# A change to a kernel

A Trainium2 kernel in Tile. Each change is traced through the code before it is run; then its result is given, and at the end why.

## The inputs

From the reference program:

~~~python
D_MODEL = 1024
BATCH = 1
SEQ = 1024
DEPTH = 1
GRID_W = 64
CTX_LEN = 256
D_BRANCH = D_MODEL // 2
NA_HEAD_DIM = 64
NA_HEADS = D_BRANCH // NA_HEAD_DIM
WIN_ROWS = 8
WIN_COLS = 16
Q_COLS = 16
BAND_COLS = min(Q_COLS + WIN_COLS, GRID_W)
SHORT_CONV_W = 3
CONF_CONV_W = 31
N_BRANCH = 3
EPS = 1e-6
NEG_INF = -1e30
A_Q = 0 * D_BRANCH
A_K = 1 * D_BRANCH
A_V = 2 * D_BRANCH
A_Z = 3 * D_BRANCH
B_B = 4 * D_BRANCH
B_C = 5 * D_BRANCH
B_V = 6 * D_BRANCH
B_Z = 7 * D_BRANCH
C_GLU = 8 * D_BRANCH
C_Z = 10 * D_BRANCH
GATES = 11 * D_BRANCH
D_IN = GATES + N_BRANCH * D_MODEL
kernel_name = 'hybrid_na_shortconv_conformer_dit'
_drawn_inputs = setup_inputs
def setup_inputs(seed: int = 0) -> dict:
    key = jax.random.key(seed)
    ks = jax.random.split(key, 20)
    def nrm(k, shape, scale):
        return jax.random.normal(k, shape, jnp.float32) * scale
    return {
        'x': nrm(ks[0], (BATCH, SEQ, D_MODEL), 1.0),
        'c': nrm(ks[1], (BATCH, D_MODEL), 1.0),
        'ctx': nrm(ks[2], (BATCH, CTX_LEN, D_MODEL), 1.0),
        'c_ctx': nrm(ks[3], (D_MODEL,), 1.0),
        'norm_g': 1.0 + nrm(ks[4], (DEPTH, D_MODEL), 0.05),
        'w_ada': nrm(ks[5], (DEPTH, D_MODEL, 3 * D_MODEL), D_MODEL ** -0.5),
        'b_ada': nrm(ks[6], (DEPTH, 3 * D_MODEL), 0.02),
        'w_in': nrm(ks[7], (DEPTH, D_MODEL, D_IN), D_MODEL ** -0.5),
        'q_norm_g': 1.0 + nrm(ks[8], (DEPTH, NA_HEAD_DIM), 0.05),
        'k_norm_g': 1.0 + nrm(ks[9], (DEPTH, NA_HEAD_DIM), 0.05),
        'rpb': nrm(ks[10], (DEPTH, NA_HEADS, 2 * WIN_ROWS - 1, 2 * WIN_COLS - 1), 0.1),
        'conv_short_w': nrm(ks[11], (DEPTH, SHORT_CONV_W, D_BRANCH), SHORT_CONV_W ** -0.5),
        'conv_conf_w': nrm(ks[12], (DEPTH, CONF_CONV_W, D_BRANCH), CONF_CONV_W ** -0.5),
        'conv_conf_b': nrm(ks[13], (DEPTH, D_BRANCH), 0.02),
        'ln_conf_g': 1.0 + nrm(ks[14], (DEPTH, D_BRANCH), 0.05),
        'ln_conf_b': nrm(ks[15], (DEPTH, D_BRANCH), 0.02),
        'w_out_a': nrm(ks[16], (DEPTH, D_BRANCH, D_MODEL), D_BRANCH ** -0.5),
        'w_out_b': nrm(ks[17], (DEPTH, D_BRANCH, D_MODEL), D_BRANCH ** -0.5),
        'w_out_c': nrm(ks[18], (DEPTH, D_BRANCH, D_MODEL), D_BRANCH ** -0.5),
        'w_o': nrm(ks[19], (DEPTH, D_MODEL, D_MODEL), D_MODEL ** -0.5),
    }
def setup_inputs(seed=0):
    import zlib
    import numpy as np
    out = dict(_drawn_inputs(seed))
    spreads = {}
    factors = {'ctx': 3.369,
     'q_norm_g': 8.0,
     'k_norm_g': 8.0,
     'rpb': 49.503,
     'conv_conf_b': 8.0,
     'ln_conf_g': 7.172,
     'ln_conf_b': 27.228}
    for name, (base, spread) in spreads.items():
        noise = np.random.default_rng([zlib.crc32(name.encode()), seed]).standard_normal(out[name].shape)
        drawn = base * np.exp(spread * noise) if base else spread * noise
        out[name] = __import__('jax').numpy.asarray(drawn.astype(out[name].dtype))
    for name, factor in factors.items():
        out[name] = (out[name] * factor).astype(out[name].dtype)
    return out
~~~

## The kernel

This version passes the check below. Parts that the changes do not touch are left out, as marked.

~~~python
from contextlib import ExitStack
import concourse.bass as bass
import concourse.tile as tile
from concourse import mybir
from concourse._compat import with_exitstack
from concourse.masks import make_identity
F32 = mybir.dt.float32
F32R = mybir.dt.float32r
BF16 = mybir.dt.bfloat16
AF = mybir.ActivationFunctionType
ALU = mybir.AluOpType
AX = mybir.AxisListType
PSUM = bass.MemoryType.PSUM
DRAM = bass.MemoryType.DRAM
P = 128
D = 1024
KT = 8
S = 1024
L = 256
EPS = 1e-6
HD = 64
IMG_W = 48
TYPE_OFF = (0, 288, 672)
MASK_N = 960
MASK_PAD = 1024
WARM = 10
NT = 2
ROWS = 14
LAG = 3
EARLY = 6
RAW1 = 6
CTX_AT = (8, 3, 3, 3)
LO_POOL, LO_POOL2, W_POOL = (7,), (4, 5, 6, 7), (0, 1, 2, 4, 5, 6)
CTX_ROWS = {0: 1, 1: 2, 2: 3, 3: 4, 4: 5, 5: 6, 6: 7, 7: 7}
@with_exitstack
def tile_hybrid(ctx: ExitStack, tc, x, xT, cx, cond, crow, ng, w_ada, b_ada, wqkv, wz,
# ... lines 37 to 39 left out
    cst = ctx.enter_context(tc.tile_pool(name="cst", bufs=1))
    hctx = ExitStack()
    hp_pool = hctx.enter_context(tc.tile_pool(name="hT", bufs=1))
    edge = ctx.enter_context(tc.tile_pool(name="edge", bufs=1, side="right"))
    edge.tile([P, 32], F32, name="edge")
    rp = ctx.enter_context(tc.tile_pool(name="rp", bufs=6, side="right"))
    wctx = ExitStack()
    wp = wctx.enter_context(tc.tile_pool(name="w", bufs=9, side="right"))
    dram = ctx.enter_context(tc.tile_pool(name="dram", bufs=1, space=DRAM))
    mctx = ExitStack()
    ps_m = mctx.enter_context(tc.tile_pool(name="ps_m", bufs=2, space=PSUM))
    ps_q = mctx.enter_context(tc.tile_pool(name="ps_q", bufs=1, space=PSUM))
    cst.tile([P, 56], F32, name="pad0")
    ident = cst.tile([P, P], F32, name="ident")
    make_identity(nc, ident)
    ones = cst.tile([P, P], F32, name="ones")
    pool.memset(ones, 1.0)
    half_neg = cst.tile([P, 8], F32, name="half_neg")
    pool.memset(half_neg, -0.5)
    def const(src, shape, name):
        t = cst.tile(shape, F32, name=name)
        nc.sync.dma_start(t, src)
        return t
    def rsqrt_mean(dst, ss, n, k):
        pool.tensor_scalar(out=dst, in0=ss, scalar1=1.0 / n, scalar2=EPS, op0=ALU.mult, op1=ALU.add)
        pool.tensor_tensor(out=dst, in0=dst, in1=half_neg[:, :k], op=ALU.pow)
    def split_chunk(src, n, lo_eng, raw=None):
        wp = state["wp"]
        if raw is None:
            raw = wp.tile([P, 384], F32, tag="wr", name="wr", bufs=3)
            nc.sync.dma_start(raw[:, :n], src)
        hi = wp.tile([P, 384], F32R, tag="wh", name="wh")
        act.copy(hi[:, :n], raw[:, :n])
        lo = wp.tile([P, 384], F32R, tag="wl", name="wl")
        state["lo"] = lo_eng.tensor_tensor(out=lo[:, :n], in0=raw[:, :n], in1=hi[:, :n].bitcast(F32), op=ALU.subtract)
        return hi, lo
    def load_w(src, kts, lo_eng):
        parts = []
        for k0 in range(0, kts, 3):
            n = min(3, kts - k0)
            hi, lo = split_chunk(src[:, k0 * P : (k0 + n) * P], n * P, lo_eng)
            for i in range(n):
                parts.append((hi[:, i * P : (i + 1) * P], lo[:, i * P : (i + 1) * P]))
        return parts
    def mm3(ps, terms):
        n = len(terms)
        for i, (ah, al, bh, bl) in enumerate(terms):
            pe.matmul(ps, ah, bh, start=i == 0, stop=False)
            pe.matmul(ps, ah, bl, start=False, stop=False)
            pe.matmul(ps, al, bh, start=False, stop=i == n - 1)
    def qkv_weights(hp):
        return [split_chunk(wqkv[hp, :, k * 384 : (k + 1) * 384], 384, (dve, pool)[k % 2]) for k in range(KT)]
    vd = [dram.tile([S, P], F32, name=f"vd{i}") for i in range(4)]
    yad = [dram.tile([P, S], F32, name=f"yad{i}") for i in range(4)]
    ud = [dram.tile([P, S], F32, name=f"ud{i}") for i in range(4)]
    zad = [dram.tile([P, S], F32, name=f"zad{i}") for i in range(4)]
    zbd = [dram.tile([P, S], F32, name=f"zbd{i}") for i in range(4)]
    ysd = [[[dram.tile([P, S], F32, name=f"ysd{n}{i}{h}") for h in range(2)] for i in range(4)] for n in range(2)]
    zcd = [dram.tile([P, S], F32, name=f"zcd{i}") for i in range(4)]
    cvd = [dram.tile([P, S], F32, name=f"cvd{i}") for i in range(4)]
    gd = [dram.tile([P, S], F32, name=f"gd{i}") for i in range(3 * KT)]
    td = [[dram.tile([P, 512], F32, name=f"td{i}{j}") for j in range(4)] for i in range(4)]
    ZA, BG, CG, BV, BZ, CA, CGL, CZ, GT = 0, 4, 8, 12, 16, 20, 24, 28, 32
    B512 = [slice(0, 512), slice(512, 1024)]
    state = {"wp": wp}
    qg8 = cst.tile([P, 1], F32, name="qg8")
    kgn = cst.tile([P, 1], F32, name="kgn")
    def qkv(hp, w=None, cts=None, first=(), psc=None, mid=None):
        w = w or qkv_weights(hp)
        qT = a1.tile([P, S], F32, tag="qT", name="qT")
        kT = a1.tile([P, 8, P], F32, tag="kT", name="kT")
        kcT = a1.tile([P, L], F32, tag="kcT", name="kcT")
        tms = []
        def image(ts):
            for t in ts:
# ... lines 115 to 117 left out
                else:
                    ps = ps_m.tile([P, 512], F32, tag="m", name="ps")
                    mm3(ps[:, :384], [(hcols(0, k, sl), hcols(1, k, sl), w[k][0], w[k][1]) for k in range(KT)])
                tm = a1.tile([P, 256], F32, tag="tm", name="tm", bufs=5)
                raw = a1.tile([P, 384], F32, tag="raw", name="raw", bufs=3)
# ... lines 123 to 126 left out
                if t % 4 == 3:
                    hf = t // 4
                    ps = ps_q.tile([P, 512], F32, tag="q", name="psq")
# ... lines 130 to 133 left out
                    ps = ps_q.tile([P, 512], F32, tag="q", name="psk")
# ... lines 135 to 139 left out
        def values():
            vb = a1.tile([P, 8, P], F32, tag="vb", name="vb")
            vsrc = vd[hp].rearrange("(r j c) d -> j r c d", r=16, j=8, c=8)
            for j in range(8):
                nc.sync.dma_start(vb[:, j, :], vsrc[j])
            return vb
        def context():
            if not state["vc"]:
                a1.tile([P, 2 * L], F32R, tag="cht", name="cht", bufs=4)
            state["vc"] = 1
            vc = [a1.tile([P, 2, P], F32R, tag=f"vc{h}", name="vc") for h in range(2)]
            pc = psc or [ps_m.tile([P, 512], F32, tag="m", name="psc"), ps_q.tile([P, 512], F32, tag="q", name="psc")]
            for k in range(KT):
                if cts:
                    cht = cts[k // 2][:, k % 2]
                else:
                    cht = a1.tile([P, 2 * L], F32R, tag="cht", name="cht", bufs=4)
# ... lines 157 to 164 left out
            pst_ = ps_q.tile([P, 512], F32, tag="q", name="pskc")
            for t in range(2):
                tm = a1.tile([P, 256], F32, tag="tm", name="tmc", bufs=5)
                raw = a1.tile([P, 384], F32, tag="raw", name="rawc", bufs=3)
# ... lines 169 to 188 left out
        state[hp] = (qT, kT, kcT, vb, vc)
    def norm(ps, dst, n):
        sq = a1.tile([P, 256], F32, tag="sqh", name="sqh", bufs=1)
        act.activation(sq[:, : n * HD], ps, AF.Square)
        ss = cst.tile([P, 4], F32, tag="ssh", name="ssh", bufs=3)
        dve.tensor_reduce(out=ss[:, :n], in_=sq[:, : n * HD].rearrange("p (h d) -> p h d", d=HD), axis=AX.X, op=ALU.add)
        rsqrt_mean(ss[:, :n], ss[:, :n], HD, n)
        dve.tensor_tensor(out=dst.rearrange("p (h d) -> p h d", d=HD), in0=ps.rearrange("p (h d) -> p h d", d=HD),
                          in1=ss[:, :n].rearrange("p (h o) -> p h o", o=1).broadcast_to([P, n, HD]), op=ALU.mult)
    hlf = [[hp_pool.tile([P, 2, 512], F32R, name=f"ha{k}") for k in range(KT)]]
    def hcols(part, k, sl):
        o = sl.start // 512
        return hlf[o][k][:, part, sl.start - o * 512 : sl.stop - o * 512]
    chd = dram.tile([KT, P, 2 * L], F32, name="chd")
    def tmp(name="tmp"):
        return rp.tile([P, 512], F32, tag="tmp", name=name)
    a1ctx = ExitStack()
    a1 = a1ctx.enter_context(tc.tile_pool(name="a1", bufs=1))
    A_t = cst.tile([P, KT, 2], F32, name="A_t")
    state["vc"] = 0
    B_t = cst.tile([P, KT, 2], F32, name="B_t")
    def glu(i, load=None):
        for _ in glu_steps(i, load):
            pass
    def glu_steps(i, load=None):
# ... lines 214 to 216 left out
        for b in range(2):
            ps = ps_m.tile([P, 512], F32, tag="m", name="gps")
# ... lines 219 to 224 left out
        for b in range(2):
            ps = ps_m.tile([P, 512], F32, tag="m", name="aps")
# ... lines 227 to 229 left out
    with tc.tile_pool(name="st", bufs=1) as st, tc.tile_pool(name="ps_t", bufs=1, space=PSUM) as pst:
        zr = rp.tile([P, 512], F32R, tag="tmp", name="zr")
        dve.tensor_copy(zr, half_neg[:, 0:1].broadcast_to([P, 512]))
        warm = pst.tile([P, 512], F32, tag="t", name="warm", bufs=NT)
        for i in range(WARM):
            pe.matmul(warm, zr[:, :P], zr, start=True, stop=True)
        def row4k(name, dt=F32):
            return st.tile([P, D], dt, tag="row", name=name, bufs=ROWS)
        def four(t):
            return t.rearrange("p (a b n) -> p a b n", a=2, b=2)
        def two(t):
            return t.rearrange("p (a n) -> p a n", a=2)
        cond_t = const(cond, [P, KT, 2], "cond_t")
        sig = cst.tile([P, KT, 2], F32, name="sig")
        act.activation(sig, cond_t, AF.Sigmoid)
        dve.tensor_tensor(out=cond_t, in0=cond_t, in1=sig, op=ALU.mult)
        def silu_rows(i):
            r = row4k("sc1") if i else st.tile([P, D], F32, name="sc")
            for h in range(2):
                ps = pst.tile([P, 512], F32, tag="t", name="c_ps", bufs=NT)
                for k in range(4):
                    pe.transpose(out=ps[:, k * P : k * P + P], in_=cond_t[:, 4 * h + k, i : i + 1].broadcast_to([P, P]), identity=ident)
                if i:
                    act.copy(r[:, B512[h]], ps)
                else:
                    dve.tensor_copy(r[:, B512[h]], ps)
            return four(r)
        def load_w_ada(k):
            ws = []
            for j in (1, 0):
                w = four(hp_pool.tile([P, D], F32, tag=f"hb{7 - 2 * k - j}", name="wada") if 2 * k + j < EARLY else row4k("wada"))
                nc.sync.dma_start(w, four(w_ada[j, k]))
                ws.append(w)
            return ws
        def load_x(src, t, x_):
            nc.sync.dma_start(x_, four(src[t * P : (t + 1) * P, :]))
            return x_
        def normed(xt, eng=dve):
            sq = st.tile([P, 2, 2, 256], BF16, tag="sq", name="sq")
            ss = st.tile([P, 1], F32, tag="ss", name="ss", bufs=2)
            act.activation(sq, xt, AF.Square, accum_out=ss)
            rs = st.tile([P, 1], F32, tag="rs", name="rs", bufs=2)
            rsqrt_mean(rs, ss, D, 1)
            eng.tensor_scalar(out=xt, in0=xt, scalar1=rs, scalar2=None, op0=ALU.mult)
            return xt
        def modulated(k, tiles, i, hi, lo, on=act, sub=dve):
            n = len(tiles) * P
            pt = pst.tile([P, 512], F32, tag="t", name="xT_ps", bufs=NT)
# ... lines 278 to 281 left out
            xh = st.tile([P, 512], F32, tag="xh", name="xh", bufs=3)
# ... lines 283 to 290 left out
        b1 = cst.tile([P, KT], F32, name="b1")
        pool.tensor_scalar(out=b1, in0=b_t[:, 8:16], scalar1=1.0, scalar2=None, op0=ALU.add)
        x0 = [load_x(x, t, four(a1.tile([P, D], F32, tag=("qT", "kT", "vb")[t], name="xt")) if t < 3 else four(row4k("xt"))) for t in range(4)]
        wa = [load_w_ada(0)]
        scx = silu_rows(1)
        first = [ps_m.tile([P, 512], F32, tag="m", name="ps") for t in range(2)]
        first += [pst.tile([P, 512], F32, tag="k", name="ps", bufs=3) for t in range(3)]
        first.append(ps_q.tile([P, 512], F32, tag="q", name="ps"))
        dx = st.tile([P, KT, 2], F32, name="dx")
        w0 = []
        def image_ada(k):
            junk = st.tile([P, 2, 2, 256], BF16, tag="junk", name="junk", bufs=1)
            da = st.tile([P, 2], F32, tag="da", name="da", bufs=2)
            for j in range(2):
                dve.scalar_tensor_tensor(out=junk, in0=wa[k][j], scalar=1.0, in1=sc, op0=ALU.mult, op1=ALU.mult,
                                         accum_out=da[:, j : j + 1])
            dve.tensor_scalar(out=A_t[:, k, 0:1], in0=da[:, 0:1], scalar1=b1[:, k : k + 1], scalar2=ng_t[:, k : k + 1], op0=ALU.add, op1=ALU.mult)
            state["ada"] = dve.tensor_scalar(out=B_t[:, k, 0:1], in0=da[:, 1:2], scalar1=b_t[:, k : k + 1], scalar2=None, op0=ALU.add)
        def ctx_ada(i):
            k, j = i // 2, i % 2
            w, d = wa[k][j], dx[:, k, j : j + 1]
            if i not in CTX_ROWS:
                junk = st.tile([P, 2, 2, 256], BF16, tag="junk", name="junk", bufs=1)
                dve.scalar_tensor_tensor(out=junk, in0=w, scalar=1.0, in1=scx, op0=ALU.mult, op1=ALU.mult, accum_out=d)
            else:
                pool.tensor_tensor(out=w, in0=w, in1=scx, op=ALU.mult)
                sq = st.tile([P, 2, 2, 256], BF16, tag="sq", name="sq")
                act.activation(sq, w, AF.Identity, accum_out=d)
# ... lines 319 to 322 left out
        def outer(k, ts):
            for t in ts:
                o, sl = first[t][:, :384], slice(t * P, t * P + P)
                pe.matmul(o, hcols(0, k, sl), w0[k][0], start=k == 0, stop=False)
                pe.matmul(o, hcols(0, k, sl), w0[k][1], start=False, stop=False)
                pe.matmul(o, hcols(1, k, sl), w0[k][0], start=False, stop=k == KT - 1)
        hlf.append([])
        def second(k):
            hlf[1].append(hp_pool.tile([P, 2, 512], F32R, tag=f"hb{k}", name=f"hb{k}"))
            modulated(k, x1, 0, hcols(0, k, slice(512, 768)), hcols(1, k, slice(512, 768)), act, (dve, pool)[k in LO_POOL2])
            outer(k, (4, 5))
# ... lines 334 to 361 left out
        def rest_image():
            x1 = [normed(load_x(x, t, four(row4k("xt")))) for t in (6, 7)]
            for k in range(KT):
                modulated(k, x1, 0, hcols(0, k, slice(768, S)), hcols(1, k, slice(768, S)), (act, dve)[k % 4 > 0])
# ... lines 366 to 371 left out
        def load_rows(src):
            hi, lo = row4k("ghi", F32R), row4k("glo", F32R)
            for o in range(0, D, 384):
                sl = slice(o, min(o + 384, D))
                raw = wp.tile([P, 384], F32, tag="wr", name="wr", bufs=3)
                n = sl.stop - o
                nc.sync.dma_start(raw[:, :n], src[:, sl])
                act.copy(hi[:, sl], raw[:, :n])
                dve.tensor_tensor(out=lo[:, sl], in0=raw[:, :n], in1=hi[:, sl].bitcast(F32), op=ALU.subtract)
            return [(hi[:, k * P : k * P + P], lo[:, k * P : k * P + P]) for k in range(KT)]
        def context_h():
            for k in range(0, KT, 2):
                c = two(row4k("ch0", F32R))
                for i in range(2):
                    modulated(k + i, xc, 1, c[:, i, :L], c[:, i, L:], dve, pool)
                nc.sync.dma_start(chd[k : k + 2].rearrange("k p n -> p k n"), c.bitcast(F32))
                ch0.append(c)
        def middle():
            g = glu_steps(0, load_rows)
            for c in (0, 1, 0):
                context_h() if c else next(g, None)
# ... lines 393 to 397 left out
        qkv(0, w0, ch0, first, [pst.tile([P, 512], F32, tag="k", name="psc", bufs=3) for _ in range(2)], middle)
        w1 = [split_chunk(wqkv[1, :, k * 384 : k * 384 + 384], 384, (dve, pool)[k % 2], w1raw[k] if k < RAW1 else None)
              for k in range(KT)]
    with tc.tile_pool(name="at", bufs=1, reuse_waits="tile") as at, \
            tc.tile_pool(name="ps_s", bufs=1, space=PSUM) as ps_s, \
            tc.tile_pool(name="ps_p", bufs=2, space=PSUM) as ps_p:
        mk = []
        mka = at.tile([P, 2, MASK_PAD], BF16, name="mka")
# ... lines 406 to 414 left out
        for h in range(2):
            t = at.tile([P, S], F32R, name=f"qlz{h}")
# ... lines 417 to 419 left out
        for i in range(4):
            t = at.tile([P, 768], F32, name=f"pbuf{i}")
# ... lines 422 to 424 left out
        def stacks(hp, h):
# ... lines 426 to 428 left out
            qd = at.tile([P, S], F32R, tag=f"qd{h}", name="qd")
            ql = qlz[h]
            ks = at.tile([P, 8, P], F32R, tag=f"ks{h}", name="ks")
            kc = at.tile([P, L], F32R, tag=f"kc{h}", name="kc")
            vs = at.tile([P, 8, P], F32R, tag=f"vs{h}", name="vs")
# ... lines 434 to 443 left out
        def attend(hp):
            ya = at.tile([P, 16, 64], F32, tag="ya", name="ya", bufs=1)
            for h in range(2):
# ... lines 447 to 451 left out
                for hf in range(2):
                    v = at.tile([P, 12, IMG_W], F32, tag="vimg", name="vimg", bufs=2)
                    nc.sync.dma_start(v, rpbs[head, :, 4 - 4 * hf : 16 - 4 * hf])
                    vt.append(v)
                for cb in range(4):
# ... lines 457 to 461 left out
                    for hf in range(2):
                        bias = at.tile([P, 384], F32, tag="bias", name="bias", bufs=3)
# ... lines 464 to 467 left out
                        sl = ps_s.tile([P, 512], F32, tag="sl", name="sl")
                        sc = ps_s.tile([P, 512], F32, tag="sc", name="sc")
# ... lines 470 to 476 left out
                        mn = cst.tile([P, 4], F32, tag="mn", name="mn", bufs=4)
# ... lines 478 to 490 left out
                    py = ps_s.tile([P, 512], F32, tag="py", name="py")
                    for g in range(0, n + 2, 2):
                        m = min(2, n + 2 - g)
                        pp = ps_p.tile([P, 512], F32, tag="pp", name="pp")
# ... lines 495 to 499 left out
                        ph = at.tile([P, 512], F32R, tag="ph", name="ph", bufs=3)
                        act.copy(ph[:, : m * 256], pp[:, : m * 256])
                        plo = at.tile([P, 512], F32R, tag="plo", name="plo", bufs=3)
                        dve.tensor_tensor(out=plo[:, : m * 256], in0=pp[:, : m * 256], in1=ph[:, : m * 256].bitcast(F32), op=ALU.subtract)
                        for c in range(m):
                            a = chunks[g + c][1]
                            cs_ = slice(c * 256, c * 256 + 256)
                            pe.matmul(py[:, :256], a, ph[:, cs_], start=g + c == 0, stop=False)
                            state["py"] = pe.matmul(py[:, :256], a, plo[:, cs_], start=False, stop=g + c == n + 1)
                    yl = at.tile([P, 256], F32, tag="yl", name="yl", bufs=2)
                    act.copy(yl[hs], py[os, :256])
                    dve.tensor_tensor(out=ya[hs, :, cb * 16 : cb * 16 + 16],
                                      in0=py[hs, :256].rearrange("p (r c) -> p r c", c=16),
                                      in1=yl[hs].rearrange("p (r c) -> p r c", c=16), op=ALU.add)
            nc.sync.dma_start(yad[hp], ya.rearrange("p r c -> p (r c)"))
        def plain(ct, dst, gate=False):
            w = load_w(wz[ct], KT, pool)
            for b in range(2):
                ps = ps_m.tile([P, 512], F32, tag="m", name="zaps")
                mm3(ps, [(w[k][0], w[k][1], hcols(0, k, B512[b]), hcols(1, k, B512[b])) for k in range(KT)])
                t = tmp("flt")
                act.activation(t, ps, AF.Sigmoid)
                if not gate:
                    dve.tensor_tensor(out=t, in0=ps, in1=t, op=ALU.mult)
                nc.sync.dma_start(dst[:, B512[b]], t)
        def h_sums(j):
            def whole(o, k):
                t = tmp("hsum")
                pool.tensor_tensor(out=t, in0=hlf[o][k][:, 0].bitcast(F32), in1=hlf[o][k][:, 1].bitcast(F32), op=ALU.add)
                return t
            def less(i, a, b):
                pool.tensor_tensor(out=b, in0=a, in1=b, op=ALU.subtract)
                nc.sync.dma_start(td[i][j], b)
            t1, b12 = whole(0, j), whole(1, j)
            less(0, b12, t1)
            b22 = whole(1, 4 + j)
            less(2, b22, b12)
            less(1, b22, t1)
            b21 = whole(0, 4 + j)
            less(3, b21, t1)
        for hp in range(4):
            attend(hp)
            if hp < 3:
                qkv(hp + 1, w1 if hp == 0 else None)
            if hp < 3:
                with tc.issue_after(state["bias"].ins):
                    for j in ((0,), (1, 2), (3,))[hp]:
                        h_sums(j)
# ... lines 548 to 554 left out
    sp = sctx.enter_context(tc.tile_pool(name="sp", bufs=1, reuse_waits="tile"))
# ... lines 556 to 558 left out
    def s512(name, tag="s", bufs=5, dt=F32):
        return sp.tile([P, 512], dt, tag=tag, name=name, bufs=bufs)
    def split(hi, lo, src, eng):
        act.copy(hi, src)
        eng.tensor_tensor(out=lo, in0=src, in1=hi.bitcast(F32), op=ALU.subtract)
    def sub(eng, dst, a, b):
        eng.tensor_tensor(out=dst, in0=a, in1=b, op=ALU.subtract)
    def pair(t):
        return t[:, 0], t[:, 1]
    B11 = [pair(hlf[0][j]) for j in range(4)]
    B21 = [pair(hlf[0][4 + j]) for j in range(4)]
    B22 = [pair(hlf[1][4 + j]) for j in range(4)]
    T = [[pair(sp.tile([P, 2, 512], F32R, name=f"T{i}_{j}")) for j in range(4)] for i in (1, 2, 3)]
    T4 = [pair(hlf[1][j]) for j in range(4)]
    def load_t(blocks, i):
        for j in range(4):
            hi, lo = blocks[j]
            nc.sync.dma_start(lo.bitcast(F32), td[i][j])
            split(hi, lo, lo.bitcast(F32), dve)
    for i in (1, 0, 2):
        load_t(T[i], i)
    with tc.issue_after(state["py"].ins):
        for i in (6, 7):
            plain(GT + 2 * KT + i, gd[2 * KT + i], True)
    mctx.close()
    wctx.close()
    gctx = ExitStack()
    wq = gctx.enter_context(tc.tile_pool(name="wq", bufs=1, side="right", reuse_waits="tile"))
    ps_g = gctx.enter_context(tc.tile_pool(name="ps_g", bufs=6, space=PSUM, reuse_waits="tile"))
    ps_c = gctx.enter_context(tc.tile_pool(name="ps_c", bufs=1, space=PSUM, reuse_waits="tile"))
    def bank(name):
        return ps_g.tile([P, 512], F32, tag="g", name=name)
    def conv_steps():
        for i in range(4):
            u = sp.tile([P, 1056], F32, tag="upad", name="upad", bufs=2)
# ... lines 594 to 596 left out
            acc = [ps_c.tile([P, 512], F32, tag=f"cv{b}", name="cv") for b in range(2)]
            for j in range(31):
                for b in range(2):
                    src = u[:, j + b * 512 : j + b * 512 + 512]
                    if j == 0:
                        dve.tensor_scalar(out=acc[b], in0=src, scalar1=cf_t[:, i, 0:1], scalar2=None, op0=ALU.mult)
                    else:
                        dve.scalar_tensor_tensor(out=acc[b], in0=src, scalar=cf_t[:, i, j : j + 1], in1=acc[b], op0=ALU.mult, op1=ALU.add)
                yield
            for b in range(2):
                y = ev("cvo")
                act.activation(y, acc[b], AF.Identity, bias=cfb_t[:, i : i + 1])
                nc.sync.dma_start(cvd[i][:, B512[b]], y)
    conv = conv_steps()
    def conv_step(n):
        for _ in range(n):
            next(conv, None)
    def wsplit(src, eng):
        hi = wq.tile([P, 512], F32R, tag="wh", name="wh", bufs=8)
        lo = wq.tile([P, 512], F32R, tag="wl", name="wl", bufs=8)
        split(hi, lo, src, eng)
        return hi, lo
    def product(ps, w, blocks, first, last):
        for j in range(4):
            ks = slice(j * P, j * P + P)
            wh, wl = w[0][:, ks], w[1][:, ks]
            bh, bl = blocks[j]
            pe.matmul(ps, wh, bh, start=first and j == 0, stop=False, skip_group_check=True)
            pe.matmul(ps, wh, bl, start=False, stop=False, skip_group_check=True)
            pe.matmul(ps, wl, bh, start=False, stop=last and j == 3, skip_group_check=True)
    def add(ps, t, name):
        o = tmp(name)
        dve.tensor_tensor(out=o, in0=ps, in1=t, op=ALU.add)
        return o
    def ev(name):
        return sp.tile([P, 512], F32, tag="ev", name=name, bufs=4)
    def group(ct0, ct1, use0, use1, few=pool):
        raw = []
        for ct in (ct0, ct1):
            r = wq.tile([P, D], F32, tag="wr", name="wr", bufs=3)
            nc.sync.dma_start(r, wz[ct])
            raw += [r[:, :512], r[:, 512:]]
        a11, a12, a21, a22 = raw
        s1, s2, s3, s4 = (s512(f"s{i}") for i in (1, 2, 3, 4))
        a = bank("ga")
        product(a, wsplit(a11, pool), B11, True, True)
        p1 = ev("p1")
        act.copy(p1, a)
        pool.tensor_tensor(out=s1, in0=a21, in1=a22, op=ALU.add)
        sub(pool, s2, s1, a11)
        f = bank("gf")
        product(f, wsplit(s2, pool), T[1], True, True)
        u2 = ev("u2")
        dve.tensor_tensor(out=u2, in0=f, in1=p1, op=ALU.add)
        yield
        c = bank("gc")
        product(c, wsplit(s1, pool), T[0], True, True)
        v = ev("v")
        dve.tensor_tensor(out=v, in0=c, in1=u2, op=ALU.add)
        sub(pool, s3, a11, a21)
        d = bank("gd")
        product(d, wsplit(s3, pool), T[2], True, True)
        use1(1, add(d, v, "c22"))
        conv_step(4)
        product(a, wsplit(a12, pool), B21, False, True)
        use0(0, a)
        sub(few, s4, a12, s2)
        e = bank("ge")
        product(e, wsplit(s4, dve), B22, True, True)
        use0(1, add(e, v, "c12"))
        yield
        product(d, wsplit(a22, few), T4, False, True)
        use1(0, add(d, u2, "c21"))
        conv_step(3)
    def last_two(cts, uses):
        raw, sums = [], []
        for n, (ct0, ct1) in enumerate(cts):
            r = []
            for ct in (ct0, ct1):
                t = sp.tile([P, S], F32, tag="y", name="wry", bufs=2) if n else wq.tile([P, D], F32, tag="wr", name="wr", bufs=3)
                nc.sync.dma_start(t, wz[ct])
                r += [t[:, :512], t[:, 512:]]
            raw.append(r)
        two = range(2)
        def s_(n, a, b, op, name):
            t = s512(name)
            pool.tensor_tensor(out=t, in0=a, in1=b, op=op)
            return t
        x, y, z, d, a = ([None] * 2 for _ in range(5))
        s1 = [s_(n, raw[n][2], raw[n][3], ALU.add, "s1") for n in two]
        for n in two:
            c = bank("gc")
            product(c, wsplit(s1[n], pool), T[0], True, True)
            x[n] = ev("px")
            act.copy(x[n], c)
        s2 = [s_(n, s1[n], raw[n][0], ALU.subtract, "s2") for n in two]
        for n in two:
            f = bank("gf")
            product(f, wsplit(s2[n], pool), T[1], True, True)
            y[n] = ev("py")
            act.copy(y[n], f)
            dve.tensor_tensor(out=x[n], in0=f, in1=x[n], op=ALU.add)
        s3 = [s_(n, raw[n][0], raw[n][2], ALU.subtract, "s3") for n in two]
        for n in two:
            d[n] = bank("gd")
            product(d[n], wsplit(s3[n], pool), T[2], True, True)
            z[n] = add(d[n], x[n], "pz")
        for n in two:
            product(d[n], wsplit(raw[n][3], pool), T4, False, True)
            dve.tensor_tensor(out=y[n], in0=d[n], in1=y[n], op=ALU.add)
        for n in two:
            a[n] = bank("ga")
            product(a[n], wsplit(raw[n][0], pool), B11, True, True)
            for t in (x[n], z[n], y[n]):
                dve.tensor_tensor(out=t, in0=a[n], in1=t, op=ALU.add)
            uses[n][1](1, z[n])
            uses[n][1](0, y[n])
        s4 = [s_(n, raw[n][1], s2[n], ALU.subtract, "s4") for n in two]
        for n in two:
            product(a[n], wsplit(raw[n][1], pool), B21, False, True)
            uses[n][0](0, a[n])
        for n in two:
            e = bank("ge")
            product(e, wsplit(s4[n], dve), B22, True, True)
            dve.tensor_tensor(out=x[n], in0=e, in1=x[n], op=ALU.add)
            uses[n][0](1, x[n])
    open_ = []
    def run(*args):
        g = group(*args)
        next(g)
        if open_:
            next(open_.pop(), None)
        next(g)
        open_.append(g)
    def gate_out(i):
        def use(b, t):
            o = tmp("gate") if b == 0 else t
            act.activation(o, t, AF.Sigmoid)
            nc.sync.dma_start(gd[i][:, B512[b]], o)
        return use
    def zc_out(i):
        def use(b, t):
            o = tmp("zc")
            act.activation(o, t, AF.Sigmoid)
            dve.tensor_tensor(out=o, in0=t, in1=o, op=ALU.mult)
            nc.sync.dma_start(zcd[i][:, B512[b]], o)
        return use
    gates = iter([KT + k for k in range(KT)] + list(range(KT)) + [2 * KT + k for k in range(KT - 2)])
    def gate_pair():
        i, j = next(gates), next(gates)
        run(GT + i, GT + j, gate_out(i), gate_out(j))
    def spill_split(t, n, i, b, eng):
        hi, lo = (s512(nm, "hs", 4, F32R) for nm in ("ysh", "ysl"))
        split(hi, lo, t, eng)
        for h, o in enumerate((hi, lo)):
            nc.sync.dma_start(ysd[n][i][h][:, B512[b]], o.bitcast(F32))
    def a_result(i, b):
        if i < 4:
            y, z = ev("yain"), ev("zain")
            nc.sync.dma_start(y, yad[i][:, B512[b]])
            nc.sync.dma_start(z, zad[i][:, B512[b]])
            pool.tensor_tensor(out=y, in0=z, in1=y, op=ALU.mult)
            spill_split(y, 1, i, b, pool)
    def b_start(i):
        u = sp.tile([P, 1026], F32, tag="bu", name="bu", bufs=1)
        pool.memset(u[:, 0:1], 0.0)
        pool.memset(u[:, 1025:1026], 0.0)
        held = {}
        def meet(b, t):
            if b == 0 and b not in held:
                c = tmp("c11")
                act.copy(c, t)
                t = c
            if b in held:
                pool.tensor_tensor(out=u[:, 1 + b * 512 : 513 + b * 512], in0=held[b], in1=t, op=ALU.mult)
            held[b] = t
        run(CG + i, BV + i, meet, meet, dve)
        return u
    def b_end(i, u):
        y = sp.tile([P, S], F32, tag="y", name="by", bufs=2)
# ... lines 777 to 779 left out
        def last(b, t):
            z = ev("zb")
            nc.sync.dma_start(z, zbd[i][:, B512[b]])
            (pool if b else dve).tensor_tensor(out=z, in0=t, in1=z, op=ALU.mult)
            pool.tensor_tensor(out=z, in0=z, in1=y[:, B512[b]], op=ALU.mult)
            spill_split(z, 0, i, b, dve)
        g = next(gates)
        run(BG + i, GT + g, last, gate_out(g), dve)
    halves = [(i, b) for i in range(4) for b in range(2)]
# ... lines 789 to 796 left out
    for i in range(5):
        if i in (0, 2):
            run(CZ + i, CZ + i + 1, zc_out(i), zc_out(i + 1))
        else:
            gate_pair()
        conv_step(1)
        a_result(*halves.pop(0))
    next(open_.pop(), None)
    conv_step(200)
    rest = list(gates)
    last_two([(GT + rest[0], GT + rest[1]), (GT + rest[2], GT + rest[3])],
             [(gate_out(rest[0]), gate_out(rest[1])), (gate_out(rest[2]), gate_out(rest[3]))])
    gctx.close()
    sctx.close()
    hctx.close()
    wp = ctx.enter_context(tc.tile_pool(name="w2", bufs=9, side="right", reuse_waits="tile"))
    state["wp"] = wp
    kinds = (("mt", 8), ("cv", 4), ("ya0", 4), ("yb", 8), ("ya1", 4), ("bp", 0))
    pools = {n: (ctx.enter_context(tc.tile_pool(name=n, bufs=1, reuse_waits="tile")), k) for n, k in kinds}
    bp = pools["bp"][0]
    ps_x = ctx.enter_context(tc.tile_pool(name="ps_x", bufs=6, space=PSUM, reuse_waits="tile"))
    ps_l = ctx.enter_context(tc.tile_pool(name="ps_l", bufs=2, space=PSUM, reuse_waits="tile"))
    def big(name, n=S, dt=F32):
        return bp.tile([P, n], dt, tag="big", name=name, bufs=10)
    def of(kind, name, dt=F32R):
        p, k = pools[kind]
        return p.tile([P, S], dt, tag=kind, name=name, bufs=k)
    lng_t = const(lng, [P, 4], "lng_t")
    lnb_t = const(lnb, [P, 4], "lnb_t")
    cst.tile([P, 16], F32, name="pad1")
    onesr = cst.tile([P, P], F32R, name="onesr")
    cst.tile([P, 112], F32, name="pad2")
    act.copy(onesr, ones)
    def loaded(src, name, t=None):
        t = big(name) if t is None else t
        nc.sync.dma_start(t, src)
        return t
    def loaded_y(n, i, name):
        out = []
        for h in range(2):
            t = of(("ya0", "ya1")[i // 2] if n else "yb", name)
            nc.sync.dma_start(t.bitcast(F32), ysd[n][i][h])
            out.append(t)
        return out
    mt = [None] * KT
    mfin = []
    def merge(br, ys, beside=lambda dm, b: None):
        for dm in range(KT):
            w = load_w(wout[br, dm], 4, dve if dm % 2 else pool)
            gs = loaded(gd[br * KT + dm], "gs")
            if br == 1:
                mt[dm] = of("mt", "mt", F32)
            for b in range(2):
                sl = B512[b]
                ps = ps_x.tile([P, 512], F32, tag="x", name="ops")
                mm3(ps, [(w[k][0], w[k][1], ys[k][0][:, sl], ys[k][1][:, sl]) for k in range(4)])
                if br == 1:
                    dve.tensor_tensor(out=mt[dm][:, sl], in0=ps, in1=gs[:, sl], op=ALU.mult)
                else:
                    dve.tensor_tensor(out=gs[:, sl], in0=ps, in1=gs[:, sl], op=ALU.mult)
                    (pool if br == 0 else dve).tensor_tensor(out=mt[dm][:, sl], in0=mt[dm][:, sl], in1=gs[:, sl], op=ALU.add)
                beside(dm, b)
            if br == 2:
                place = ("ya0", "ya0", "ya1", "ya1", "cv", "cv", None, None)[dm]
                mh, ml = (of(place, n) if place else big(n, dt=F32R) for n in ("mh", "ml"))
                for b in range(2):
                    split(mh[:, B512[b]], ml[:, B512[b]], mt[dm][:, B512[b]], dve)
                mfin.append((mh, ml))
    yb_s = [loaded_y(0, i, "yb") for i in range(4)]
    cv = []
    yc_s = []
    ya_s = []
    gate = cst.tile([P, KT], F32, name="gate")
    def ltmp(name):
        return bp.tile([P, 512], F32, tag="ltmp", name=name, bufs=2)
    def col_sums(src_fn, res):
        for b in range(2):
            ps = ps_l.tile([P, 512], F32, tag="l", name="sums")
            ready = []
            def total(i, hi, lo):
                pe.matmul(ps, onesr, hi, start=i == 0, stop=False)
                pe.matmul(ps, onesr, lo, start=False, stop=i == 3)
            for i in range(4):
                s = src_fn(i, b)
                hi = bp.tile([P, 512], F32R, tag="lnh", name="lnh", bufs=3)
                lo = bp.tile([P, 512], F32R, tag="lnl", name="lnl", bufs=3)
                split(hi, lo, s, dve)
                ready.append((i, hi, lo))
                if i:
                    total(*ready.pop(0))
                yield
            total(*ready.pop(0))
            res.append(ps)
    def square(i, b):
        t = ltmp("sq")
        act.activation(t, cv[i][:, B512[b]], AF.Square)
        return t
    def norm_steps():
        cv.extend(loaded(cvd[i], "cvin", of("cv", "cvin", F32)) for i in range(4))
        yield
        sums = []
        yield from col_sums(lambda i, b: cv[i][:, B512[b]], sums)
        for b in range(2):
            for i in range(4):
                dve.scalar_tensor_tensor(out=cv[i][:, B512[b]], in0=sums[b], scalar=-1.0 / 512, in1=cv[i][:, B512[b]], op0=ALU.mult, op1=ALU.add)
                yield
        sums = []
        yield from col_sums(square, sums)
        var = cst.tile([P, KT], F32, name="var")
        for b in range(2):
            for t in range(4):
                j = ltmp("junk")
                dve.tensor_tensor_reduce(j[:, :P], sums[b][:, t * P : (t + 1) * P], ident, 1.0, 0.0, ALU.mult, ALU.add,
                                         var[:, b * 4 + t : b * 4 + t + 1])
            yield
        rsqrt_mean(var, var, 512, KT)
        yield
        rstd = []
        diags = []
        for b in range(2):
            j = ltmp("diag")
            for t in range(4):
                dve.tensor_scalar(out=j[:, t * P : t * P + P], in0=ident, scalar1=var[:, b * 4 + t : b * 4 + t + 1], scalar2=None, op0=ALU.mult)
            diags.append(j)
        yield
        yield
        for b in range(2):
            ps = ps_l.tile([P, 512], F32, tag="l", name="rstd")
            pe.matmul(ps, ones, diags[b], start=True, stop=True)
            rstd.append(ps)
        yield
        for i in range(4):
            z = loaded(zcd[i], "zcin")
            yh, yl_ = (of("yb", n) for n in ("ych", "ycl"))
            for b in range(2):
                c = cv[i][:, B512[b]]
                dve.tensor_tensor(out=c, in0=rstd[b], in1=c, op=ALU.mult)
                t = ltmp("lsg")
                act.activation(t, c, AF.Sigmoid, bias=lnb_t[:, i : i + 1], scale=lng_t[:, i : i + 1])
                act.activation(c, c, AF.Identity, bias=lnb_t[:, i : i + 1], scale=lng_t[:, i : i + 1])
                pool.tensor_tensor(out=c, in0=c, in1=t, op=ALU.mult)
                yield
                pool.tensor_tensor(out=z[:, B512[b]], in0=z[:, B512[b]], in1=c, op=ALU.mult)
                split(yh[:, B512[b]], yl_[:, B512[b]], z[:, B512[b]], dve)
                yield
            yc_s.append((yh, yl_))
    def gate_steps():
        cr = big("cr")
        nc.sync.dma_start(cr, crow[0:1, :].broadcast_to([P, D]))
        crs = big("crs")
        act.activation(crs, cr, AF.Sigmoid)
        pool.tensor_tensor(out=crs, in0=crs, in1=cr, op=ALU.mult)
        for k in range(KT):
            gw = big("gw")
            nc.sync.dma_start(gw, w_ada[2, k])
            yield
            dve.tensor_tensor_reduce(gw, gw, crs, 1.0, 0.0, ALU.mult, ALU.add, gate[:, k : k + 1])
        dve.tensor_tensor(out=gate, in0=gate, in1=b_t[:, 16:24], op=ALU.add)
    steps = norm_steps()
    gsteps = gate_steps()
    def beside_b(dm, b):
        if (dm, b) == (4, 0):
            ya_s.extend(loaded_y(1, i, "ya") for i in range(4))
        for _ in range(3 if dm > 1 else 0):
            next(steps, None)
    def beside_a(dm, b):
        for _ in range(1 + b):
            next(steps, None)
    merge(1, yb_s, beside_b)
    merge(0, ya_s, beside_a)
    for _ in steps:
        pass
    merge(2, yc_s, lambda dm, b: next(gsteps, None))
    for _ in gsteps:
        pass
    for dm in range(KT):
        w = load_w(wo[dm], KT, pool if dm % 2 else dve)
        xr = big("xr")
        nc.sync.dma_start(xr, xT[dm])
        for b in range(2):
            ps = ps_x.tile([P, 512], F32, tag="x", name="fin")
            sl = B512[b]
            mm3(ps, [(w[k][0], w[k][1], mfin[k][0][:, sl], mfin[k][1][:, sl]) for k in range(KT)])
            o = tmp("o")
            dve.scalar_tensor_tensor(out=o, in0=ps, scalar=gate[:, dm : dm + 1], in1=xr[:, sl], op0=ALU.mult, op1=ALU.add)
            nc.sync.dma_start(out[dm, :, sl], o)
def _mask():
    import numpy as np
    m = np.zeros((2, P, MASK_N), np.float32)
    for hf in range(2):
        for ty, cb in enumerate((0, 1, 3)):
            j0, j1 = max(0, 2 * cb - 1), min(8, 2 * cb + 3)
            r = np.arange(8)[:, None] + 8 * hf
            kr = np.arange(12)[None, :] + 4 * hf
            rs = np.clip(r - 4, 0, 8)
            okr = (kr >= rs) & (kr < rs + 8)
            c = np.arange(16)[:, None] + 16 * cb
            kc = np.arange(j0 * 8, j1 * 8)[None, :]
            st = np.clip(c - 8, 0, 48)
            okc = ((kc >= st) & (kc < st + 16)).reshape(16, j1 - j0, 8)
            ok = okr[:, None, None, :, None] & okc[None, :, :, None, :]
            n = (j1 - j0) * 96
            m[hf, :, TYPE_OFF[ty] : TYPE_OFF[ty] + n] = np.where(ok, 0.0, 1e30).reshape(P, n)
    return m
def arrays(i):
# ... lines 1002 to 1009 left out
    return {
        "x": c(x),
        "xT": c(x.T).reshape(KT, P, S),
        "cx": c(a["ctx"][0]),
        "cond": c(np.stack([a["c"][0], a["c_ctx"]], -1).reshape(KT, P, 2).transpose(1, 0, 2)),
        "crow": c(a["c"].reshape(1, D)),
# ... lines 1016 to 1019 left out
        "wz": c(w_in[:, 1536:].reshape(KT, P, 56, P).transpose(2, 1, 0, 3)).reshape(56, P, D),
        "wout": c(np.stack([a[n][0] for n in ("w_out_a", "w_out_b", "w_out_c")])
                  .reshape(3, 4, P, KT, P).transpose(0, 3, 2, 1, 4)).reshape(3, KT, P, 512),
        "wo": c(a["w_o"][0].reshape(KT, P, KT, P).transpose(2, 1, 0, 3)).reshape(KT, P, D),
        "qg": c(np.tile(a["q_norm_g"][0], 2).reshape(P, 1)),
        "kg": c(np.tile(a["k_norm_g"][0], 2).reshape(P, 1)),
# ... lines 1026 to 1033 left out
def build(ins):
    import concourse.bacc as bacc
    nc = bacc.Bacc("TRN2", target_bir_lowering=False, num_devices=1, dynamic_dma_scratch_size=1024)
    aps = {n: nc.dram_tensor(f"in_{n}", v.shape, F32, kind="ExternalInput").ap() for n, v in ins.items()}
    out = nc.dram_tensor("out_0", (KT, P, S), F32, kind="ExternalOutput").ap()
    with tile.TileContext(nc, schedule_with_timeline_sim=True) as tc:
        tile_hybrid(tc, **aps, out=out)
    return nc
def kernel(**inputs):
    from concourse.bass_utils import run_bass_kernel_spmd
    import numpy as np
    ins = arrays(inputs)
    nc = build(ins)
    r = run_bass_kernel_spmd(nc, [{f"in_{n}": v for n, v in ins.items()}], core_ids=[0])
    return np.ascontiguousarray(r.results[0]["out_0"].reshape(D, S).T).reshape(1, S, D)
~~~

## The check

Each version is built for the chip and then run in the instruction-level simulator with its race detector on. The run must end, and the outputs must be finite and agree with the reference within bounds. A version can fail by a data race, a semaphore race, a deadlock, NaN or inf, wrong values, a read of memory that it has not written, or a refusal by the build. The simulator fills memory that was never written with NaN and refuses most reads of bytes that still belong to an earlier tile. Tile gives a tile its slot at its first write; tiles of one tag take their slots in the order in which the code first writes them, while other ready work may be reordered; a deadlock over slots is found when the kernel is built.

## Change 1, to the kernel above

~~~diff
--- before.py
+++ after.py
@@ -809,15 +809,26 @@
     gctx.close()
     sctx.close()
     hctx.close()
-    wp = ctx.enter_context(tc.tile_pool(name="w2", bufs=9, side="right", reuse_waits="tile"))
-    state["wp"] = wp
+    w2 = ctx.enter_context(tc.tile_pool(name="w2", bufs=1, side="right", reuse_waits="tile"))
+    def wraw(src):
+        raw = w2.tile([P, 512], F32, tag="wr", name="wr", bufs=4)
+        nc.sync.dma_start(raw, src)
+        return raw
+    def w512(src, eng):
+        hi = w2.tile([P, 512], F32R, tag="wh", name="wh", bufs=6)
+        lo = w2.tile([P, 512], F32R, tag="wl", name="wl", bufs=6)
+        split(hi, lo, src, eng)
+        return hi, lo
+    def load4(src, eng):
+        hi, lo = w512(wraw(src), eng)
+        return [(hi[:, k * P : k * P + P], lo[:, k * P : k * P + P]) for k in range(4)]
     kinds = (("mt", 8), ("cv", 4), ("ya0", 4), ("yb", 8), ("ya1", 4), ("bp", 0))
     pools = {n: (ctx.enter_context(tc.tile_pool(name=n, bufs=1, reuse_waits="tile")), k) for n, k in kinds}
     bp = pools["bp"][0]
     ps_x = ctx.enter_context(tc.tile_pool(name="ps_x", bufs=6, space=PSUM, reuse_waits="tile"))
     ps_l = ctx.enter_context(tc.tile_pool(name="ps_l", bufs=2, space=PSUM, reuse_waits="tile"))
     def big(name, n=S, dt=F32):
-        return bp.tile([P, n], dt, tag="big", name=name, bufs=10)
+        return bp.tile([P, n], dt, tag="big", name=name, bufs=7)
     def of(kind, name, dt=F32R):
         p, k = pools[kind]
         return p.tile([P, S], dt, tag=kind, name=name, bufs=k)
@@ -842,7 +853,7 @@
     mfin = []
     def merge(br, ys, beside=lambda dm, b: None):
         for dm in range(KT):
-            w = load_w(wout[br, dm], 4, dve if dm % 2 else pool)
+            w = load4(wout[br, dm], dve if dm % 2 else pool)
             gs = loaded(gd[br * KT + dm], "gs")
             if br == 1:
                 mt[dm] = of("mt", "mt", F32)
@@ -854,14 +865,23 @@
                     dve.tensor_tensor(out=mt[dm][:, sl], in0=ps, in1=gs[:, sl], op=ALU.mult)
                 else:
                     dve.tensor_tensor(out=gs[:, sl], in0=ps, in1=gs[:, sl], op=ALU.mult)
-                    (pool if br == 0 else dve).tensor_tensor(out=mt[dm][:, sl], in0=mt[dm][:, sl], in1=gs[:, sl], op=ALU.add)
+                    (pool if br == 0 or b == 0 else dve).tensor_tensor(out=mt[dm][:, sl], in0=mt[dm][:, sl], in1=gs[:, sl], op=ALU.add)
                 beside(dm, b)
             if br == 2:
-                place = ("ya0", "ya0", "ya1", "ya1", "cv", "cv", None, None)[dm]
-                mh, ml = (of(place, n) if place else big(n, dt=F32R) for n in ("mh", "ml"))
-                for b in range(2):
-                    split(mh[:, B512[b]], ml[:, B512[b]], mt[dm][:, B512[b]], dve)
-                mfin.append((mh, ml))
+                j = dm % 4
+                if dm < 4:
+                    part(MB11, "ya0", j, mt[j][:, :512])
+                    pool.tensor_tensor(out=mt[j][:, :512], in0=mt[j][:, 512:], in1=mt[j][:, :512], op=ALU.subtract)
+                    part(MT1, "ya1", j, mt[j][:, :512])
+                else:
+                    part(MB21, "cv", j, mt[dm][:, :512])
+                    part(MB22, None, j, mt[dm][:, 512:])
+    MB11, MB21, MB22, MT1, MT2, MT3, MT4 = ([None] * 4 for _ in range(7))
+    def part(blocks, kind, j, src):
+        t = of(kind, "mb") if kind else bp.tile([P, S], F32R, tag="mb", name="mb", bufs=4)
+        t = t.rearrange("p (a n) -> p a n", a=2)
+        blocks[j] = pair(t)
+        split(*blocks[j], src, dve)
     yb_s = [loaded_y(0, i, "yb") for i in range(4)]
     cv = []
     yc_s = []
@@ -961,7 +981,8 @@
             next(steps, None)
     def beside_a(dm, b):
         for _ in range(1 + b):
-            next(steps, None)
+            if next(steps, 0) == 0:
+                next(gsteps, None)
     merge(1, yb_s, beside_b)
     merge(0, ya_s, beside_a)
     for _ in steps:
@@ -969,17 +990,69 @@
     merge(2, yc_s, lambda dm, b: next(gsteps, None))
     for _ in gsteps:
         pass
-    for dm in range(KT):
-        w = load_w(wo[dm], KT, pool if dm % 2 else dve)
-        xr = big("xr")
-        nc.sync.dma_start(xr, xT[dm])
-        for b in range(2):
-            ps = ps_x.tile([P, 512], F32, tag="x", name="fin")
-            sl = B512[b]
-            mm3(ps, [(w[k][0], w[k][1], mfin[k][0][:, sl], mfin[k][1][:, sl]) for k in range(KT)])
+    def third_sums(blocks, kind, a, b):
+        for j in range(4):
+            o = a(j) if kind == "mt" else b(j)
+            dve.tensor_tensor(out=o, in0=a(j), in1=b(j), op=ALU.subtract)
+            part(blocks, kind, j, o)
+    first, second = (lambda j: mt[j][:, :512]), (lambda j: mt[j][:, 512:])
+    b21, b22 = (lambda j: mt[4 + j][:, :512]), (lambda j: mt[4 + j][:, 512:])
+    def fin_bank(name):
+        return ps_x.tile([P, 512], F32, tag="x", name=name)
+    def part_sum(name):
+        return bp.tile([P, 512], F32, tag=("lnh", "lnl")[state["ps"] % 2], name=name, bufs=3)
+    def fin(d0):
+        def put(n, b, t):
             o = tmp("o")
-            dve.scalar_tensor_tensor(out=o, in0=ps, scalar=gate[:, dm : dm + 1], in1=xr[:, sl], op0=ALU.mult, op1=ALU.add)
-            nc.sync.dma_start(out[dm, :, sl], o)
+            dve.scalar_tensor_tensor(out=o, in0=t, scalar=gate[:, d0 + n : d0 + n + 1], in1=xr[n][:, B512[b]], op0=ALU.mult, op1=ALU.add)
+            nc.sync.dma_start(out[d0 + n, :, B512[b]], o)
+        state["ps"] = state.get("ps", 1) + 1
+        a11, a12, a21, a22 = (wraw(wo[d0 + n][:, B512[h]]) for n in range(2) for h in range(2))
+        s12, s34 = big("s12"), big("s34")
+        s1, s2, s3, s4 = s12[:, :512], s12[:, 512:], s34[:, :512], s34[:, 512:]
+        a = fin_bank("fa")
+        product(a, w512(a11, pool), MB11, True, True)
+        p1 = part_sum("p1")
+        act.copy(p1, a)
+        pool.tensor_tensor(out=s1, in0=a21, in1=a22, op=ALU.add)
+        c = fin_bank("fc")
+        product(c, w512(s1, pool), MT1, True, True)
+        v = part_sum("v")
+        dve.tensor_tensor(out=v, in0=c, in1=p1, op=ALU.add)
+        sub(pool, s2, s1, a11)
+        sub(pool, s4, a12, s2)
+        e = fin_bank("fe")
+        product(e, w512(s4, pool), MB22, True, True)
+        x = part_sum("x")
+        act.copy(x, e)
+        product(a, w512(a12, pool), MB21, False, True)
+        xr = [loaded(xT[d0 + n], "xr") for n in range(2)]
+        put(0, 0, a)
+        sub(pool, s3, a11, a21)
+        yield
+        f = fin_bank("ff")
+        product(f, w512(s2, pool), MT2, True, True)
+        dve.tensor_tensor(out=v, in0=f, in1=v, op=ALU.add)
+        dve.tensor_tensor(out=p1, in0=f, in1=p1, op=ALU.add)
+        pool.tensor_tensor(out=x, in0=x, in1=v, op=ALU.add)
+        put(0, 1, x)
+        d = fin_bank("fd")
+        product(d, w512(s3, pool), MT3, True, True)
+        dve.tensor_tensor(out=v, in0=d, in1=v, op=ALU.add)
+        put(1, 1, v)
+        yield
+        product(d, w512(a22, pool), MT4, False, True)
+        dve.tensor_tensor(out=p1, in0=d, in1=p1, op=ALU.add)
+        put(1, 0, p1)
+        yield
+    third_sums(MT2, "yb", b22, first)
+    f0, f1, f2, f3 = (fin(d) for d in (0, 2, 4, 6))
+    next(f0)
+    third_sums(MT3, "yb", b22, second)
+    next(f1)
+    third_sums(MT4, "mt", b21, first)
+    for f in (f0, f1, f0, f2, f1, f2, f3, f3, f2, f3):
+        next(f)
 def _mask():
     import numpy as np
     m = np.zeros((2, P, MASK_N), np.float32)
~~~

### Trace

1. The diff, hunk by hunk.
 - Pool `w2`: `bufs=9` chunk tags of [P,384] become `wr` (4 × [P,512] F32), `wh` and `wl` (6 each). `load4`, `w512` and `wraw` replace `load_w` here, and `state["wp"]` is no longer reassigned.
 - `big`: 10 to 7 slots of 4 KiB.
 - `merge`: weights through `load4`. The b == 0 add of branch 2 moves to `pool`. The `mh`/`ml` split becomes `part` into `ya0`, `ya1`, `cv` and a new tag `mb` (4 × 4 KiB).
 - `beside_a`: advances `gsteps` once `steps` is exhausted.
 - Final product: a direct 8-term `mm3` becomes four generators `fin(0,2,4,6)` using seven block products, `third_sums` into `yb` and `mt`, PSUM tag `x` (6 banks), `lnh`/`lnl` for partial sums.

2. Names. After the hunk, no printed line calls `load_w` once pool `w` is closed, as `merge` uses `load4` and the last loop is gone. `split`, `sub`, `pair` and `product` are defined at function level before use. `first` and `second` are rebound after `outer` and the old `second(k)` were last called. `part` and the `MB`/`MT` lists are defined before `merge(1, ...)`. `next(steps, 0) == 0` is true only on exhaustion, because the generator yields None. This closes.

3. Space. In KiB per partition: mt 32, cv 16, ya0 16, yb 32, ya1 16 = 112; `bp` = big 28 + mb 16 + ltmp 4 + lnh 6 + lnl 6 = 60; `w2` = 8 + 12 + 12 = 32; `rp` 12. That is 216, plus 128 bytes of `edge` and a few KiB of `cst`. Before, the same sum was 112 + 56 + 31.5 + 12 = 211.5. The old sum already exceeds the 208 that the Trainium skill's SBUF page derives from a 16 KiB scratch, but `build` passes `dynamic_dma_scratch_size=1024`. If that leaves 223 KiB (228352 bytes), 221184 + 128 leaves 7040 bytes for `cst`. The printed `cst` tiles sum to roughly 3 KiB, some being on left-out lines. It probably fits; a small doubt remains.

4. Algebra. `a11..a22` come from n then h, so a12 is row tile d0 with k = 4..7. `MT1` = B12 − B11, left in `mt[j][:, :512]`. `third_sums(MT2, "yb", b22, first)` writes T2 = B22 − T1 into `first`. MT3 = B22 − B12. MT4 = B21 − T2.
 - Output 11: a = a11·B11 + a12·B21.
 - Output 12: x = S4·B22 + (P6 + P5 + P1), with S4 = a12 − S2.
 - Output 22: v = P6 + P5 + P1 + P7.
 - Output 21: p1 = P7 + a22·T4 + P6 + P1.
 These are the Winograd identities with the sign of T4 turned, so `add` is right. The values are correct if the kernel runs.

5. PSUM accumulation. Does `product(a, w512(a12, pool), MB21, False, True)` accumulate onto a live partial sum? Bank `a` stays held from `fin_bank("fa")` until `put(0, 0, a)`, so no other `start` hits it. `d` likewise. The PSUM page says that hardware allows a synchronised read mid-group; here `act.copy(p1, a)` reads `a` after the first product has ended with `stop=True`. Stage one uses three banks per generator, six for two, all released in stage one.

6. Slots of `ya0`, `ya1`, `cv`, `yb`, `mt`. Each receives a new generation only after the old readers: 4 `MB11` in `ya0` after merge 0, 4 `MB21` in `cv` after `for _ in steps`, MT2 and MT3 = 8 in `yb` after merge 2. MT4 j = 0 takes a slot of `mt`; its subtraction is the last read of `mt[0]`, so `mt[0]` frees before the new tile's first write. No cycle here.

7. Order of the generators. `next(f0)`, `next(f1)`, then f0, f1, f0, f2, f1, f2, f3, f3, f2, f3. So: f0 stage 1, f1 stage 1, f0 stage 2, f1 stage 2, f0 stage 3, f2 stage 1, and so on, three resumes each.

8. `big`, 7 slots. f0 stage 1 takes s12, s34, xr0, xr1; f1 stage 1 asks for 4 more, 8 in all. The eighth is f1's xr1, first read by f1's `put(1, 1, v)` in stage 2. It can wait for f0's s12, freed after `w512(s2, pool)` in f0 stage 2, which does not itself need f1's xr1. This tag alone closes.

9. `lnh`/`lnl`, 3 slots each. `state["ps"]` goes 2, 3, 4, 5, so f0 and f2 use `lnh`, f1 and f3 use `lnl`. f2 stage 1 comes after f0 stage 3, f3 stage 1 after f1 stage 3. Closes.

10. `wr`, 4 slots. `a11, a12, a21, a22 = (wraw(...) ...)` writes four tiles, so f0 fills all four. Last readers in f0: a11 and a21 at `sub(pool, s3, a11, a21)`, a12 at `w512(a12, pool)`, all in stage 1. a22 is read by s1, but again by `product(d, w512(a22, pool), MT4, False, True)`, in stage 3. Hence after f0 stage 1 only three slots can be freed.
 f1 stage 1 writes four more: a11, a12, a21 take the three freed slots, and f1's a22 must wait until f0's a22 is read by stage 3's `act.copy` and `pool` subtraction.

11. Can f0 stage 3 run before f1's a22 is loaded? Its split writes new `wh` and `wl` tiles. In code order the `wh` tiles are:
 - f0 stage 1: a11, s1, s4, a12 (numbers 1 to 4);
 - f1 stage 1: a11, s1, s4, a12 (5 to 8);
 - f0 stage 2: s2, s3 (9, 10);
 - f1 stage 2: s2, s3 (11, 12);
 - f0 stage 3: a22 (13).
 Tiles of one tag are first written in code order, so number 13 comes after number 6, the split of f1's s1. That one reads `pool.tensor_tensor(out=s1, in0=a21, in1=a22, op=ALU.add)`, which needs f1's a22.

12. The circle: f1's a22 DMA waits for f0's a22 slot; that slot waits for `wh` number 13; 13 waits behind number 6; 6 waits for f1's s1; s1 waits for f1's a22. Could more slots or reordering break it? All four `wr` slots are accounted for: one with f0's a22 and three with f1's a11, a12, a21, none of which can be released, since a21 is still to be read by the blocked s1 sum and a11 and a12 by later ones. The six `wh` slots do not matter, because the order within the tag binds, not the count. Even f0 stage 2 (number 9) sits behind number 6. Reordering other ready work does not touch any of these edges.

13. Does the earlier `group` show a count that disagrees? There, `wr` holds two [P,D] tiles per group with 3 slots. `run` does the new group's first stage while the previous group holds only its ct1 tile: 2 + 1 = 3. The new code would need 4 for f1 plus 1 held by f0, so 5, and has 4. The difference is a real shortage.

14. Remaining places. The Pool operands added are all SBUF. PSUM operands go to `act` or `dve`, with one PSUM tensor input each. `gsteps` starting in merge 0 holds `crs` plus short-lived `gw` in `big`, well under 7 slots. Nothing there fails earlier.

15. Weighing. The algebra, PSUM use and other tags hold. The shortage of `wr` slots between f0's held a22 and f1's load is met on every schedule that keeps tag order, so the forecast is a deadlock over slots found while the kernel is built. The slight space doubt of step 3 ranks well below it.

Verdict before the run: it deadlocks (chance of passing: 4 in 100).

### Result

The version deadlocked.

~~~text
DeadlockException: Deadlock detected!
Tile wr_11412 (needed by I-11413, InstDMACopy from kernel.py::815) is waiting for a slot of tag 'wr' (without tag= or offset=, a tile's tag is its name) of pool 'w2' (bufs=4); all of that tag's slots are held by wr_11302, wr_11406, wr_11408, wr_11410.
If the tiles on a line above must be live at the same time, raise bufs= for their tag or give some of them another tag.
  line 1119, in kernel: nc = build(ins)
  line 1112, in build: with tile.TileContext(nc, schedule_with_timeline_sim=True) as tc:
~~~

## Trying a fix

Step 12 of the trace found this circle. `wr_11412` is the `a22` of `f1`; `wr_11302` is the `a22` of `f0`, and `wr_11406`, `wr_11408` and `wr_11410` are the `a11`, `a12` and `a21` of `f1`. Together they fill `bufs=4`.

~~~diff
--- before.py
+++ after.py
@@ -812,10 +812,10 @@
     w2 = ctx.enter_context(tc.tile_pool(name="w2", bufs=1, side="right", reuse_waits="tile"))
     def wraw(src):
-        raw = w2.tile([P, 512], F32, tag="wr", name="wr", bufs=4)
+        raw = w2.tile([P, 512], F32, tag="wr", name="wr", bufs=5)
         nc.sync.dma_start(raw, src)
         return raw
     def w512(src, eng):
         hi = w2.tile([P, 512], F32R, tag="wh", name="wh", bufs=6)
-        lo = w2.tile([P, 512], F32R, tag="wl", name="wl", bufs=6)
+        lo = w2.tile([P, 512], F32R, tag="wl", name="wl", bufs=5)
         split(hi, lo, src, eng)
         return hi, lo
~~~

Every first stage after `f0` meets one older `a22`, so five `wr` slots suffice. Taking one from `wl` keeps `w2` at 32 KiB; each `wl` tile's product precedes the next split in code, so five close there. The remaining risk is `big`: the second `xr` of `f1` is an eighth tile for seven slots, but waits only for `s12` of `f0`, which does not need it. A pass is likely. Chance of passing: 86 in 100.

The patched version passed the check.

The pass confirms that five `wr` slots and five `wl` slots close, with `w2` still at 32 KiB; the two changed lines were not run apart, and the patched version was not run on a chip. For "waits only for `s12` of `f0`": any `big` slot that comes free serves, and that of `s12` ends first in code order. The patch cures the fault, keeps the overlap of the generators and gives up one `wl` slot.

## Why change 1 failed

The deciding rule is that tiles of one tag are first written in code order, which the check states: a tile must not be left waiting for a slot whose last read writes a tile of some tag, when an instruction that needs the waiting tile writes an earlier tile of that tag. Before the change, `load_w` split each chunk of `wo` at once and no raw tile was kept for a later stage, so three `wr` slots were enough.

On a chip. The build stops while the instructions are being ordered, so no program exists and nothing reaches a chip.

The trace in hindsight. Steps 10 to 12 decided it, and step 13's count of five against four names what the patched version supplies. The recounts agree: `wh` numbers 6 and 13, three resumes per generator, 216 KiB against 211.5 KiB before, 7040 bytes left for `cst` under the guess at the scratch, and three `wr` slots of `group` for 2 + 1 tiles. The patched version has the same total of 216 KiB, so its pass settles the space doubt of step 3, which rested partly on left-out `cst` lines and on that guess. It also supports the algebra of step 4 within the check's bounds, and step 8's reading of `big`, where an eighth tile waits for one of seven slots.

To carry over. When a loop body is split into generators that are interleaved, count for each tag the tiles that an earlier generator still holds at its yield plus those that the next one loads before that holder's last read, and compare the sum with `bufs`. If the sum is greater, see whether that last read writes, or waits for the write of, a tile of a tag in which a write that needs the blocked tile comes earlier in code order. A sum above `bufs` alone is no deadlock: the eighth `big` tile waits, but no earlier write in a tag of the awaited reader needs it.
